# Block buffers, background right-factor work and attention bias table rearranged around the seven-product FFN

A Trainium2 kernel in Tile, reviewed for correctness before it was run.

## The reference

~~~python
import math
import jax, jax.numpy as jnp
from jax import lax
import numpy as np
D_MODEL = 1024
BATCH = 1
SEQ = 512
DEPTH = 2
N_A_LAYERS = DEPTH // 2
N_B_LAYERS = DEPTH - N_A_LAYERS
CONV_WIDTH = 31
HEAD_DIM = 64
N_HEADS = D_MODEL // HEAD_DIM
N_KV_HEADS = N_HEADS // 4
GROUP = N_HEADS // N_KV_HEADS
WINDOW = 128
BLOCK = 128
N_BUCKETS = 32
MAX_DISTANCE = 128
D_FF = -(-8 * D_MODEL // (3 * 256)) * 256
EPS = 1e-6
NEG_INF = -1e30
kernel_name = "yoco_conformer_swa_sink_hybrid"
def rmsnorm(x, g):
    xf = x.astype(jnp.float32)
    xf = xf * lax.rsqrt(jnp.mean(xf * xf, axis=-1, keepdims=True) + EPS)
    return (xf * g.astype(jnp.float32)).astype(x.dtype)
def layernorm(x, g, b):
    xf = x.astype(jnp.float32)
    mu = jnp.mean(xf, axis=-1, keepdims=True)
    var = jnp.mean(jnp.square(xf - mu), axis=-1, keepdims=True)
    y = (xf - mu) * lax.rsqrt(var + EPS) * g.astype(jnp.float32) + b.astype(jnp.float32)
    return y.astype(x.dtype)
def swiglu_ffn(x, w_up, w_down):
    gate, up = jnp.split(x @ w_up, 2, axis=-1)
    return (jax.nn.silu(gate) * up) @ w_down
def conformer_conv(x, w_pw1, b_pw1, w_dw, b_dw, ln_g, ln_b, w_pw2, b_pw2):
    a = jax.nn.glu(x @ w_pw1 + b_pw1, axis=-1)
    y = lax.conv_general_dilated(
        a, w_dw[:, None, :].astype(a.dtype), window_strides=(1,),
        padding=((CONV_WIDTH - 1, 0),),
        dimension_numbers=('NWC', 'WIO', 'NWC'),
        feature_group_count=D_MODEL) + b_dw
    y = jax.nn.silu(layernorm(y, ln_g, ln_b))
    return y @ w_pw2 + b_pw2
def t5_causal_bucket(dist):
    max_exact = N_BUCKETS // 2
    d = jnp.maximum(dist, 0)
    log_ratio = jnp.log(jnp.maximum(d, 1).astype(jnp.float32) / max_exact) / math.log(MAX_DISTANCE / max_exact)
    large = max_exact + (log_ratio * (N_BUCKETS - max_exact)).astype(jnp.int32)
    large = jnp.minimum(large, N_BUCKETS - 1)
    return jnp.where(d < max_exact, d, large)
def banded_sink_attention(q, k, v, sinks, rel_bias):
    B, S = q.shape[0], q.shape[1]
    nb = S // BLOCK
    qb = q.reshape(B, nb, BLOCK, N_KV_HEADS, GROUP, HEAD_DIM)
    kb = k.reshape(B, nb, BLOCK, N_KV_HEADS, HEAD_DIM)
    vb = v.reshape(B, nb, BLOCK, N_KV_HEADS, HEAD_DIM)
    pad = ((0, 0), (1, 0), (0, 0), (0, 0), (0, 0))
    k_band = jnp.concatenate([jnp.pad(kb, pad)[:, :-1], kb], axis=2)
    v_band = jnp.concatenate([jnp.pad(vb, pad)[:, :-1], vb], axis=2)
    s = jnp.einsum('bnqhgd,bnkhd->bnhgqk', qb, k_band,
                   preferred_element_type=jnp.float32) * (HEAD_DIM ** -0.5)
    qi = jnp.arange(BLOCK, dtype=jnp.int32)
    kj = jnp.arange(2 * BLOCK, dtype=jnp.int32)
    dist = qi[:, None] + BLOCK - kj[None, :]
    in_window = (dist >= 0) & (dist < WINDOW)
    bias = rel_bias.astype(jnp.float32)[t5_causal_bucket(dist)]
    bias = jnp.transpose(bias, (2, 0, 1)).reshape(N_KV_HEADS, GROUP, BLOCK, 2 * BLOCK)
    key_pos = (jnp.arange(nb, dtype=jnp.int32)[:, None] - 1) * BLOCK + kj[None, :]
    mask = in_window[None, :, :] & (key_pos >= 0)[:, None, :]
    s = jnp.where(mask[None, :, None, None], s + bias, NEG_INF)
    sink = sinks.astype(jnp.float32).reshape(N_KV_HEADS, GROUP, 1, 1)
    m = jnp.maximum(jnp.max(s, axis=-1, keepdims=True), sink)
    p = jnp.exp(s - m)
    probs = p / (jnp.sum(p, axis=-1, keepdims=True) + jnp.exp(sink - m))
    o = jnp.einsum('bnhgqk,bnkhd->bnqhgd', probs.astype(v.dtype), v_band)
    return o.reshape(B, S, N_HEADS * HEAD_DIM)
def setup_inputs(seed: int = 0) -> dict:
    key = jax.random.key(seed)
    ks = jax.random.split(key, 24)
    f32 = jnp.float32
    D, HD, KVD = D_MODEL, N_HEADS * HEAD_DIM, N_KV_HEADS * HEAD_DIM
    nrm = lambda k, shape, scale: jax.random.normal(k, shape, f32) * scale
    gain = lambda k, shape: 1.0 + 0.05 * jax.random.normal(k, shape, f32)
    return {
        "x": jax.random.normal(ks[0], (BATCH, SEQ, D), f32),
        "norm_mix": gain(ks[1], (DEPTH, D)),
        "norm_ffn": gain(ks[2], (DEPTH, D)),
        "conv_w_pw1": nrm(ks[3], (N_A_LAYERS, D, 2 * D), D ** -0.5),
        "conv_b_pw1": nrm(ks[4], (N_A_LAYERS, 2 * D), 0.02),
        "conv_w_dw": nrm(ks[5], (N_A_LAYERS, CONV_WIDTH, D), CONV_WIDTH ** -0.5),
        "conv_b_dw": nrm(ks[6], (N_A_LAYERS, D), 0.02),
        "conv_ln_g": gain(ks[7], (N_A_LAYERS, D)),
        "conv_ln_b": nrm(ks[8], (N_A_LAYERS, D), 0.02),
        "conv_w_pw2": nrm(ks[9], (N_A_LAYERS, D, D), D ** -0.5),
        "conv_b_pw2": nrm(ks[10], (N_A_LAYERS, D), 0.02),
        "norm_kv": gain(ks[11], (D,)),
        "w_kv": nrm(ks[12], (D, 2 * KVD), D ** -0.5),
        "w_q": nrm(ks[13], (N_B_LAYERS, D, HD), D ** -0.5),
        "w_o": nrm(ks[14], (N_B_LAYERS, HD, D), HD ** -0.5),
        "sinks": nrm(ks[15], (N_B_LAYERS, N_HEADS), 0.5),
        "rel_bias": nrm(ks[16], (N_BUCKETS, N_HEADS), 0.5),
        "ffn_w_up": nrm(ks[17], (DEPTH, D, 2 * D_FF), D ** -0.5),
        "ffn_w_down": nrm(ks[18], (DEPTH, D_FF, D), D_FF ** -0.5),
        "norm_final": gain(ks[19], (D,)),
    }
def reference(x, norm_mix, norm_ffn, conv_w_pw1, conv_b_pw1, conv_w_dw, conv_b_dw,
              conv_ln_g, conv_ln_b, conv_w_pw2, conv_b_pw2, norm_kv, w_kv, w_q, w_o,
              sinks, rel_bias, ffn_w_up, ffn_w_down, norm_final):
    B, S = x.shape[0], x.shape[1]
    h = x
    k_shared = v_shared = None
    for l in range(DEPTH):
        if l < N_A_LAYERS:
            i = l
            h = h + conformer_conv(rmsnorm(h, norm_mix[l]), conv_w_pw1[i], conv_b_pw1[i],
                                   conv_w_dw[i], conv_b_dw[i], conv_ln_g[i], conv_ln_b[i],
                                   conv_w_pw2[i], conv_b_pw2[i])
        else:
            if l == N_A_LAYERS:
                kv = rmsnorm(h, norm_kv) @ w_kv
                k_flat, v_flat = jnp.split(kv, 2, axis=-1)
                k_shared = k_flat.reshape(B, S, N_KV_HEADS, HEAD_DIM)
                v_shared = v_flat.reshape(B, S, N_KV_HEADS, HEAD_DIM)
            j = l - N_A_LAYERS
            q = (rmsnorm(h, norm_mix[l]) @ w_q[j]).reshape(B, S, N_HEADS, HEAD_DIM)
            attn = banded_sink_attention(q, k_shared, v_shared, sinks[j], rel_bias)
            h = h + attn @ w_o[j]
        h = h + swiglu_ffn(rmsnorm(h, norm_ffn[l]), ffn_w_up[l], ffn_w_down[l])
    return rmsnorm(h, norm_final)
_drawn_inputs = setup_inputs
def setup_inputs(seed=0):
    import zlib
    import numpy as np
    out = dict(_drawn_inputs(seed))
    spreads = {}
    factors = {'conv_b_pw1': 3.659, 'conv_ln_b': 4.162, 'norm_kv': 4.739, 'sinks': 8.0}
    for name, (base, spread) in spreads.items():
        noise = np.random.default_rng([zlib.crc32(name.encode()), seed]).standard_normal(out[name].shape)
        drawn = base * np.exp(spread * noise) if base else spread * noise
        out[name] = __import__('jax').numpy.asarray(drawn.astype(out[name].dtype))
    for name, factor in factors.items():
        out[name] = (out[name] * factor).astype(out[name].dtype)
    return out
~~~

## The kernel before

This version deadlocked:

~~~text
DeadlockException: Deadlock detected!
Tile blocks248_1733 (needed by I-1769, InstTensorScalarPtr from kernel.py::870) is waiting for a slot of tag 'blocks' of pool 'blocks' (bufs=2); all of that tag's slots are held by blocks236_1677, blocks247_1732.
Tile raw314_2246 (needed by I-2247, InstDMACopy from kernel.py::181) is waiting for a slot of tag 'raw' of pool 'wts' (bufs=4); all of that tag's slots are held by raw243_1719, raw288_1987, raw291_2019, raw311_2214.
Tile whi292_2022 (needed by I-2024, InstTensorCopy from kernel.py::229) is waiting for a slot of tag 'whi' of pool 'wts' (bufs=4); all of that tag's slots are held by whi268_1865, whi283_1927, whi285_1956, whi289_1990.
If the tiles on a line above must be live at the same time, raise bufs= for their tag or give some of them another tag.
  line 1138, in kernel: with tile.TileContext(nc, schedule_with_timeline_sim=True) as tc:
~~~

Parts that the change does not touch are left out, as marked.

~~~python
from contextlib import ExitStack, nullcontext
import numpy as np
import concourse.bass as bass
import concourse.tile as tile
from concourse import mybir
from concourse.masks import make_identity
from concourse._compat import with_exitstack
F32 = mybir.dt.float32
F32R = mybir.dt.float32r
AF = mybir.ActivationFunctionType
ALU = mybir.AluOpType
PSUM = bass.MemoryType.PSUM
DRAM = bass.MemoryType.DRAM
P = 128
D = 1024
S = 512
FF = 2816
KT = D // P
FT = FF // P
TAPS = 31
PAD = TAPS - 1
NH = 16
HD = 64
NBLK = S // P
BAND = 2 * P
NBUCKET = 32
EPS = 1e-6
NEG = -1e30
N_WARM = 9
HALVES0 = ((0, 1), (1, 4), (4, 7), (7, 11))
HALVES1 = ((0, 1), (1, 5), (5, 9))
PLAIN = (1, 1)
LAST = (9, 11)
ROUNDS = (3, 4, 3, 4, 3, 4, 4, 5)
N_DIAG = (0, 0, 0, 0, 0, 0, 0, 4)
N_DVE = (9, 8, 9, 8, 9, 8, 8, 4)
ROUND_COLS = [4 * sum(ROUNDS[:ct]) for ct in range(KT + 1)]
Q_HEADS = [g * 8 + s * 4 + j for g in range(2) for j in range(4) for s in range(2)]
HEAD_COLS = np.concatenate([np.arange(h * HD, (h + 1) * HD) for h in Q_HEADS])
PARAM_COLS = {}
# ... lines 41 to 45 left out
NPARAM = _c
def chunk_plan():
# ... lines 48 to 50 left out
    def pw2():
        for g in range(2):
            for kp in range(KT // 2):
                plan.append(("pw2", kp, g))
    def ups(layer, lo, hi):
        for pair in range(lo, hi):
# ... lines 57 to 59 left out
            for half in range(2):
                for which in range(2):
                    plan.append(("up", layer, pair, half, which))
    def ffn(layer, lo, hi):
        ups(layer, lo, hi)
        for g in range(2):
            for kp in range(lo, hi):
                plan.append(("down", layer, kp, g))
    pw1()
    pw2()
    for part in HALVES0:
        ffn(0, *part)
    for part in range(2):
        for half in range(2):
            plan.append(("kv", part, half))
    for quarter in range(4):
        for half in range(2):
            plan.append(("q", half, quarter))
    for part in range(2):
        for g in range(2):
            for kp in range(2):
                plan.append(("o", part * 2 + kp, g))
    for part in HALVES1:
        ffn(1, *part)
    ups(1, *LAST)
    for kp in range(*LAST):
        for g in range(2):
            plan.append(("down", 1, kp, g))
    return plan
PLAN = chunk_plan()
CHUNKS = [c for c in dict.fromkeys(PLAN) if c[0] != "prod"]
CHUNKS += [("up", layer, pair, half, which) for layer in range(2) for pair in range(PLAIN[layer], FT // 2)
           for which in range(2) for half in range(2)]
CHUNK_AT = {c: i for i, c in enumerate(CHUNKS)}
# ... lines 94 to 146 left out
def hybrid_trunk(ctx: ExitStack, tc: tile.TileContext, xT, W, prm_in, wdw_in, rnd_in, sinks, relb, onehot, fin, out):
    nc = tc.nc
    cpool = ctx.enter_context(tc.tile_pool(name="const", bufs=1))
    quads = ctx.enter_context(tc.tile_pool(name="quads", bufs=11))
    wpool = ctx.enter_context(tc.tile_pool(name="wts", bufs=4))
    tmp = ctx.enter_context(tc.tile_pool(name="tmp", bufs=5))
    small = ctx.enter_context(tc.tile_pool(name="small", bufs=4))
    ps = ctx.enter_context(tc.tile_pool(name="ps", bufs=8, space=PSUM))
    dpool = ctx.enter_context(tc.tile_pool(name="dram", bufs=1, space=DRAM))
    ctr = [0]
    def uid(s):
        ctr[0] += 1
        return f"{s}{ctr[0]}"
    def bank():
        return ps.tile([P, 512], F32, tag="bank", name=uid("bank"))
    def quad(dt=F32R):
        return quads.tile([P, 4, 512], dt, tag="quad", name=uid("quad"))
    def temp():
        return tmp.tile([P, 512], F32, tag="tmp", name=uid("tmp"))
# ... lines 166 to 168 left out
    raws, splits = {}, {}
    str_pool = [None]
    DMA_AHEAD, SPLIT_AHEAD = 6, 3
    lo_engine = [nc.vector]
    split_limit, held = [2 * KT], [()]
    four = {}
    def load_block(i):
        _, layer, pair, j = PLAN[i]
        if j == 0:
            four[layer, pair] = str_pool[0].tile([P, 3, 1024], F32, tag="blocks", name=uid("blocks"))
        if j < 2:
            r = raws[i] = wpool.tile([P, 1024], F32, tag="raw", name=uid("raw"), bufs=4)
# ... lines 181 to 199 left out
    def load(upto):
        while stream["dma"] < min(len(PLAN), upto):
            i = stream["dma"]
            if PLAN[i][0] == "prod":
                if str_pool[0] is None:
                    return
                load_block(i)
                stream["dma"] += 1
                continue
            r = wpool.tile([P, 1024], F32, tag="raw", name=uid("raw"), bufs=4)
# ... lines 210 to 220 left out
    def split_chunk(i):
        r = block(i) if PLAN[i][0] == "prod" else raws.pop(i)
        stream["split"] = i + 1
        hi = wpool.tile([P, 1024], F32R, tag="whi", name=uid("whi"))
        lo = wpool.tile([P, 1024], F32R, tag="wlo", name=uid("wlo"))
        with ExitStack() as hold:
            for ins in held[0]:
                hold.enter_context(tc.issue_after(ins))
            done = (nc.scalar.copy(hi, r).ins, lo_engine[0].tensor_sub(lo, r, f32(hi)).ins)
        splits[i] = (hi, lo)
        return done
    class Turn:
        last = None
        def __call__(self, op, *args, **kw):
            with tc.issue_after(self.last) if self.last is not None else nullcontext():
                self.last = op(*args, **kw).ins
    jobs, background, rate, seen = [], [], [0], [0]
    def job(gen, *points):
        jobs.append([gen, points, 0])
    def due_at(points, g):
        for (g0, n0), (g1, n1) in zip(points, points[1:]):
# ... lines 242 to 244 left out
    def pace():
        g = seen[0] = seen[0] + 1
        for j in list(jobs):
            while j[2] < due_at(j[1], g):
# ... lines 249 to 252 left out
    def tick(n):
        while n > 0 and background:
            if next(background[0], "end") == "end":
                background.pop(0)
            else:
                n -= 1
# ... lines 259 to 265 left out
    def get(*key):
        advance()
        pace()
        due[0] += rate[0]
        tick(int(due[0]))
        due[0] -= int(due[0])
# ... lines 272 to 296 left out
    HALF = (slice(0, 256), slice(256, 512))
    hT = cpool.tile([P, KT, S], F32, tag="h", name="h")
    h = [hT[:, i, :] for i in range(KT)]
    prm = cpool.tile([P, NPARAM], F32, tag="prm", name="prm")
    conv_stage = ExitStack()
    cv = conv_stage.enter_context(tc.tile_pool(name="conv", bufs=2))
    wdw = cv.tile([P, KT, TAPS], F32, tag="wdw", name="wdw", bufs=1)
    nc.scalar.dma_start(prm, prm_in)
    warm = small.tile([P, 4], F32, tag="warm", name="warm")
# ... lines 306 to 308 left out
    for i in range(2):
        early.append(tuple(wpool.tile([P, 1024], dt, tag=tag, name=uid(tag), **kw) for dt, tag, kw in
                           ((F32, "raw", dict(bufs=4)), (F32R, "whi", {}), (F32R, "wlo", {}))))
    rnd = cv.tile([P, ROUND_COLS[-1]], F32, tag="rnd", name="rnd", bufs=1)
    nc.scalar.dma_start(early[0][0][:, 0:256], W[0][:, 0:256])
# ... lines 314 to 326 left out
    ones_c = cpool.tile([P, 1], F32, tag="ones_c", name="ones_c")
    nc.gpsimd.memset(ones_c, 1.0)
    ones_m = cpool.tile([P, P], F32, tag="ones_m", name="ones_m")
# ... lines 330 to 333 left out
    ident = cpool.tile([P, P], F32, tag="ident", name="ident")
    make_identity(nc, ident)
    eye = cpool.tile([P, 32], F32, tag="eye", name="eye")
# ... lines 337 to 339 left out
    mhalf = cpool.tile([P, 4], F32, tag="mhalf", name="mhalf")
# ... lines 341 to 344 left out
    class Rms:
# ... lines 346 to 359 left out
        def step1(self):
# ... lines 361 to 367 left out
            ms = small.tile([P, 4], F32, tag="ms", name=uid("ms"))
            self.had = nc.vector.tensor_scalar(ms, st[:, 0:4], 1.0 / D, EPS, op0=ALU.mult, op1=ALU.add).ins
            self.rs = small.tile([P, 4], F32, tag="rs", name=uid("rs"))
# ... lines 371 to 379 left out
        for n in range(NBLK):
            matmul(pb[:, n * P:(n + 1) * P], cols[:, n:n + 1].to_broadcast([P, P]), ident, start=n == 0,
                   stop=n == NBLK - 1, skip_group_check=True)
        return pb
    def new_bc():
        return tmp.tile([P, 512], F32, tag="rsbc", name=uid("rsbc"), bufs=1)
    def split_scaled(dst, src, g):
        nc.scalar.mul(dst[0], src, g)
        nc.vector.scalar_tensor_tensor(dst[1], src, g, f32(dst[0]), op0=ALU.mult, op1=ALU.subtract)
    def split(dst, src):
        nc.scalar.copy(dst[0], src)
        nc.vector.tensor_sub(dst[1], src, f32(dst[0]))
    def cut(pair, tok):
        return pair[0][:, tok], pair[1][:, tok]
    def down_group(keys, act_of):
        banks = [bank() for _ in range(4)]
        last = len(keys) - 1
        for ci, (key, kts) in enumerate(keys):
            whi, wlo = get(*key)
            order = [(k, m) for k in range(2) for m in range(4)]
            if ci == last:
                order = [(k, m) for m in range(4) for k in range(2)]
            for k, m in order:
                sl = slice(m * P, (m + 1) * P)
                mm3(banks[m], (whi[:, k, sl], wlo[:, k, sl]), act_of(kts + k), ci == 0 and k == 0, ci == last and k == 1)
        return banks
    def ffn_part(layer, part, xg, rms=None, on_h=None):
        lo, hi = (HALVES0, HALVES1)[layer][part]
        hid = ffn_prod(layer, lo, hi, xg) if rms is None else ffn_up(layer, lo, hi, xg, rms)
        for g in range(2):
            banks = down_group([(("down", layer, kp, g), 2 * (kp - lo)) for kp in range(lo, hi)], lambda kt: hid[kt])
            for m in range(4):
                t = h[g * 4 + m]
                nc.vector.tensor_add(t, banks[m], t)
                if on_h is not None:
                    on_h(g * 4 + m)
    def ffn_up(layer, lo, hi, xg, rms):
        hid = Act(2 * (hi - lo))
        def evac(pair, banks):
            rs_bc = rms.step2()
            for m in range(2):
                t1, t2 = temp(), temp()
                nc.vector.tensor_mul(t1, banks[m], rs_bc)
                nc.scalar.activation(t1, t1, AF.Silu)
                nc.vector.tensor_mul(t2, banks[2 + m], rs_bc)
                nc.gpsimd.tensor_mul(t2, t1, t2)
                split(hid[2 * (pair - lo) + m], t2)
        for pair in range(lo, hi):
            banks = [bank() for _ in range(4)]
            for half in range(2):
                for which in range(2):
                    whi, wlo = get("up", layer, pair, half, which)
                    order = [(k, m) for k in range(4) for m in range(2)]
                    if half == 1:
                        order = [(k, m) for m in range(2) for k in range(4)]
                    for k, m in order:
                        sl = slice(m * P, (m + 1) * P)
                        mm3(banks[which * 2 + m], (whi[:, k, sl], wlo[:, k, sl]), xg[half * 4 + k],
                            half == 0 and k == 0, half == 1 and k == 3)
                    if half == 0 and which == 1:
                        rms.step1()
            evac(pair, banks)
        return hid
    def right_factors(row, x):
        tiles = [str_pool[0].tile([P, 3, 1024], F32, tag="blocks", name=uid("blocks")) for _ in range(2)]
        b = [[t[:, n] for n in range(2)] for t in tiles]
        t3 = tiles[0][:, 2]
        def parts(j, src, sign=1):
            hi, lo = quad_of(j)
            if sign > 0:
                nc.scalar.copy(hi, src)
                nc.vector.tensor_sub(lo, src, f32(hi))
            else:
                nc.scalar.mul(hi, src, -1.0)
                nc.vector.scalar_tensor_tensor(lo, src, -1.0, f32(hi), op0=ALU.mult, op1=ALU.subtract)
        def quad_of(j):
            q = quads.tile([P, 2, 4, 256], F32R, tag="quad", name=uid("quad"))
            x[j] = q
            return tuple(q[:, n].rearrange("p k s -> p (k s)") for n in range(2))
        def rows(half):
            for k in range(4):
                i = half * 4 + k
                dst = tiles[half][:, 0:2].rearrange("p j (k s) -> p j k s", k=4)[:, :, k, :]
                row(i, dst)
                if k % 2:
                    yield
        (b11, b12), (b21, b22) = b
        yield from rows(0)
        parts(0, b11)
        yield
        yield from rows(1)
        parts(1, b21)
        yield
        nc.vector.tensor_sub(t3, b22, b12)
        nc.vector.tensor_sub(b12, b11, b12)
        yield
        nc.vector.tensor_add(b11, b22, b12)
        parts(2, b11, -1)
        yield
        parts(3, b12)
        yield
        parts(4, t3)
        yield
        parts(5, b22)
        yield
        nc.vector.tensor_sub(b21, b11, b21)
        parts(6, b21)
        yield
    def ffn_prod(layer, lo, hi, xs):
        hid = Act(2 * (hi - lo))
        for pair in range(lo, hi):
            a, b, c = (bank() for _ in range(3))
            g1, g2 = temp(), temp()
            def halves(t):
                return t.rearrange("p (m s) -> p m s", m=2)
            def hidden(u, g, tok):
                i = 2 * (pair - lo)
                nc.vector.scalar_tensor_tensor(g, u, -1.0, g, op0=ALU.mult, op1=ALU.mult)
                split(tuple(q[:, i % 4:i % 4 + 2, tok] for q in hid.q[i // 4]), halves(g))
            def product(j, dst, first, last):
                whi, wlo = get("prod", layer, pair, j)
                x = xs[j]
                for n, (k, m) in enumerate((k, m) for m in range(2) for k in range(4)):
                    sl = slice(m * P, (m + 1) * P)
                    mm3(dst[:, m * 256:(m + 1) * 256], (whi[:, k, sl], wlo[:, k, sl]), (x[:, 0, k, :], x[:, 1, k, :]),
                        first and n == 0, last and n == 7, skip_group_check=True)
            def copied(src):
                t = temp()
# ... lines 508 to 527 left out
    class Next:
# ... lines 529 to 538 left out
        def later(self):
            for g in self.gains[1:]:
                self.x[g] = Act(KT)
                for i in range(KT):
                    split_scaled(self.x[g][i], h[i], col(g, i))
                    yield
    def four_by(dt=F32):
        return [q[:, i, :] for q in (quad(dt), quad(dt)) for i in range(4)]
    with conv_stage:
        sk = cpool.tile([P, NH], F32, tag="sk", name="sk")
        fd = dpool.tile([16, NH, 3 * P], F32, tag="fd", name="fd")
        f1 = dpool.tile([1, NH * 3 * P], F32, tag="f1", name="f1")
        def table_in():
            nonlocal oh, lhs
            t = temp()
            oh, lhs = t[0:NBUCKET + 1, 0:3 * P], t[0:NBUCKET + 1, 3 * P:3 * P + NH]
            nc.sync.dma_start(sk, sinks.to_broadcast([P, NH]))
            nc.sync.dma_start(lhs[0:NBUCKET, :], relb)
            nc.sync.dma_start(oh, onehot)
            nc.gpsimd.memset(lhs[NBUCKET:NBUCKET + 1, :], NEG)
        oh = lhs = None
        def table():
            pf = bank()
            fs = temp()[0:NH, 0:3 * P]
            nc.tensor.matmul(pf[0:NH, 0:3 * P], lhs, oh, start=True, stop=True)
            nc.scalar.mul(fs, pf[0:NH, 0:3 * P], -1.0)
            nc.scalar.mul(sk, sk, -1.0)
            nc.sync.dma_start(f1.rearrange("o (h k) -> (o h) k", h=NH), fs)
        def table_rows():
            nc.sync.dma_start(fd.rearrange("q h k -> q (h k)"), f1.to_broadcast([16, NH * 3 * P]))
        x = Act(KT)
        y = four_by()
# ... lines 571 to 578 left out
        tables = [quads.tile([P, 64, 32], F32, tag="quad", name=uid("tables")) for _ in range(2)]
        sel3 = cv.tile([P, 3], F32, tag="sel", name="sel", bufs=1)
# ... lines 581 to 583 left out
        nc.vector.scalar_tensor_tensor(sel, ident[:, 64:128:32], 1.0 / D, sel, op0=ALU.mult, op1=ALU.add)
        def next_of(kind, tiles):
            used[kind] += 1
            return tiles[used[kind] % len(tiles)]
        acts, dves = Turn(), Turn()
        weights_of = {}
# ... lines 590 to 628 left out
        class Conv:
# ... lines 630 to 648 left out
            def gate(self):
                ct = self.ct
                rs_bc = rms0.step2()
                a = self.a = cv.tile([P, PAD + S], F32, tag="apad", name=uid("apad"), bufs=3)
                nc.gpsimd.memset(a[:, 0:PAD], 0.0)
                sig = temp()
                nc.vector.tensor_mul(sig, self.gt, rs_bc)
                gated = nc.scalar.activation(sig, sig, AF.Sigmoid, bias=col("b1", KT + ct)).ins
                nc.vector.tensor_mul(self.lin, self.lin, rs_bc)
                self.gated = nc.vector.scalar_tensor_tensor(a[:, PAD:], self.lin, col("b1", ct), sig, op0=ALU.add,
                                                            op1=ALU.mult).ins
                n = S + 4 * (self.r - 1)
                q = self.q = cv.tile([P, 4, S + 4 * (max(ROUNDS) - 1)], F32, tag="shifted", name=uid("shifted"), bufs=4)
                row = PAD + S
                ad = dpool.tile([P, row], F32, tag=uid("rows"), name=uid("rowsd"))
                copies(nc.sync.dma_start, ad, a)
                for s in range(4):
                    copies(nc.sync.dma_start, q[s * 32:(s + 1) * 32, :, 0:n],
                           bass.AP(tensor=ad.tensor, offset=ad.offset + self.j0 + s,
                                   ap=[[row, 32], [32 * row, 4], [1, n]]))
                for n in range(self.n_diag):
                    with tc.issue_after(gated):
# ... lines 671 to 694 left out
            def products(self):
                ct, acc = self.ct, None
                for j in range(self.nd, self.j0):
                    pr = next_of(0, slots)
                    src = self.a[:, j:j + S]
                    if acc is None:
                        nc.scalar.activation(pr, src, AF.Identity, scale=self.tap(j), bias=col("bdw", ct))
                        acc = pr
                        continue
# ... lines 704 to 755 left out
        def last_sums(b, c, half):
            tok = HALF[half]
            halves_turn(nc.vector.tensor_copy, y[KT - 1][:, tok], c[half])
            sq = next_of(1, sqs)
            silu_after.append(nc.scalar.square(sq[:, tok], c[half]).ins)
            for i, t in enumerate((y[KT - 1], sq)):
                for n in range(2 * half, 2 * half + 2):
# ... lines 763 to 765 left out
        def scales(b):
# ... lines 767 to 769 left out
            mv, m2, var, rr = (small.tile([P, 4], F32, tag=n, name=uid(n)) for n in ("mv", "m2", "var", "rr"))
# ... lines 771 to 778 left out
        def inside(ct):
            def at(half, n):
# ... lines 781 to 789 left out
                    convs[0].products()
                    convs[0].taps()
                if half == 1 and n == 7 and ct == 2:
                    convs[0].rounds()
                    convs[0].last()
                if (half, n) == (1, 3) and 3 <= ct < KT - 2:
                    convs[ct - 2].rounds()
                    convs[ct - 2].last()
                if half == 1 and n == 7:
                    if ct == 3:
                        table()
                    if ct == 4:
                        table_rows()
                    if ct == 4:
                        shift_rows()
                    if ct in (5, 6):
                        sums(2 * ct - 10, 2 * ct - 9)
            return at
        table_in()
        for ct, c in enumerate(convs):
            c.project(inside(ct))
            if ct:
                c.begin()
        for c in convs[KT - 4:KT - 1]:
            c.rounds()
            c.last()
        split_limit[0] = 1 << 30
        held[0] = (tapped.last, convs[KT - 2].joined)
        advance()
        end = convs[KT - 1]
        end.diagonals()
        sums(KT - 4, KT - 3)
        sums(KT - 2)
        b = None
        for half in range(2):
            end.rounds(half)
            end.join(half)
            b = means() if b is None else b
            last_sums(b, end.c, half)
        pm, prs = scales(b)
        z = Act(KT)
        dve, act, ts = Turn(), Turn(), [temp() for _ in range(KT)]
        for i in range(KT):
            t, ln = ts[i], dict(scale=col("lng", i), bias=col("lnb", i))
            dve(nc.vector.tensor_sub, t, y[i], pm)
            dve(nc.vector.tensor_mul, t, t, prs)
            if i == 0:
                act(nc.scalar.activation, z[i][0], t, AF.Silu, **ln)
                act(nc.scalar.activation, t, t, AF.Silu, **ln)
            else:
                act(nc.scalar.activation, t, t, AF.Silu, **ln)
                act(nc.scalar.copy, z[i][0], t)
            if i:
                dve(nc.vector.tensor_sub, z[i - 1][1], ts[i - 1], f32(z[i - 1][0]))
        dve(nc.vector.tensor_sub, z[KT - 1][1], ts[KT - 1], f32(z[KT - 1][0]))
    def pw2(z, nxt):
        for g in range(2):
            banks = down_group([(("pw2", kp, g), 2 * kp) for kp in range(KT // 2)], lambda kt: z[kt])
            for m in range(4):
                i = g * 4 + m
                nc.vector.scalar_tensor_tensor(h[i], banks[m], col("b2", i), h[i], op0=ALU.add, op1=ALU.add)
                nxt.on_h(i)
    attn = ExitStack()
    table_pool = attn.enter_context(tc.tile_pool(name="table", bufs=1))
    bias = table_pool.tile([P, NH, BAND], F32, tag="bias", name="bias", bufs=1)
    blocks = ExitStack()
    str_pool[0] = blocks.enter_context(tc.tile_pool(name="blocks", bufs=2))
    def read_bias():
        for p in range(0, P, 16):
            yield
            nc.sync.dma_start(bias[p:p + 16, :, :],
                              bass.AP(tensor=fd.tensor, offset=fd.offset + 127 - p,
                                      ap=[[NH * 3 * P - 1, 16], [3 * P, NH], [1, BAND]]))
    base = seen[0]
    job(read_bias(), (base + 6, 0), (base + 36, 9))
    def factors(gain, n, x):
        for _ in range(7):
            yield
        rs2 = n.rms.step2().rearrange("p (j s) -> p j s", j=2)
        def row(i, dst):
            nc.vector.scalar_tensor_tensor(dst, h[i].rearrange("p (j s) -> p j s", j=2), col(gain, i), rs2,
                                           op0=ALU.mult, op1=ALU.mult)
        yield from right_factors(row, x)
    def ffn_parts(layer, parts, n, on_h=None):
        gain = n.gains[0]
        right = {}
        background.append(factors(gain, n, right))
        rate[0] = 3
        ffn_part(layer, 0, n.x[gain], n.rms)
        flush()
        rate[0] = 0
        for part in range(1, parts):
            ffn_part(layer, part, right, None, on_h if part == parts - 1 else None)
        return right
    n0 = Next(("ffn0",))
    pw2(z, n0)
    nxt = Next(("kv", "mix1"))
    if True:
        ffn_parts(0, 4, n0, nxt.on_h)
        blocks.close()
        str_pool[0] = None
        at = attn.enter_context(tc.tile_pool(name="attn", bufs=2))
        x, rms = nxt.x, nxt.rms
        background.append(nxt.later())
        rate[0] = 2
        xkv = x["kv"]
        kq = quads.tile([P, 2, 2, 512], F32R, tag="quad", name="kq")
        vq = quads.tile([P, 4, 2, 2, HD], F32, tag="quad", name=uid("vq"))
        kb = [bank() for _ in range(2)]
        for half in range(2):
            whi, wlo = get("kv", 0, half)
            for k in range(4):
                for m in range(2):
                    sl = slice(m * P, (m + 1) * P)
                    mm3(kb[m], (whi[:, k, sl], wlo[:, k, sl]), xkv[half * 4 + k],
                        half == 0 and k == 0, half == 1 and k == 3)
        rms.step1()
        vb = [bank() for _ in range(4)]
        for half in range(2):
            whi, wlo = get("kv", 1, half)
            for k in range(4):
                xh, xl = xkv[half * 4 + k]
                for n in range(4):
                    ts = slice(n * P, (n + 1) * P)
                    mm3(vb[n][:, 0:256], (xh[:, ts], xl[:, ts]), (whi[:, k, :], wlo[:, k, :]),
                        half == 0 and k == 0, half == 1 and k == 3)
            if half == 0:
                rs_bc = rms.step2()
                rs = rms.rs
                for m in range(2):
                    t = temp()
                    nc.vector.tensor_mul(t, kb[m], rs_bc)
                    split((kq[:, 0, m, :], kq[:, 1, m, :]), t)
        flush()
        rate[0] = 0
        for n in range(4):
            nc.vector.tensor_scalar(vq[:, n].rearrange("p a g c -> p (a g c)"), vb[n][:, 0:256], rs[:, n:n + 1], None,
                                    op0=ALU.mult)
        qs, os_ = {}, {}
        turn[0] = None
        def query(gp, jp, on_step=None):
            qs[gp, jp] = None
            banks = [bank() for _ in range(2)]
            for half in range(2):
                whi, wlo = get("q", half, 2 * gp + jp)
                order = [(k, m) for k in range(4) for m in range(2)]
                if half == 1:
                    order = [(k, m) for m in range(2) for k in range(4)]
                for n, (k, m) in enumerate(order):
                    sl = slice(m * P, (m + 1) * P)
                    mm3_in_turn(banks[m], (whi[:, k, sl], wlo[:, k, sl]), xq[half * 4 + k], half == 0 and k == 0, half == 1 and k == 3)
                    if half == 1 and k == 3:
                        if m == 0:
                            qs[gp, jp] = quad()
                        t = temp()
                        nc.vector.scalar_tensor_tensor(t, banks[m], -HD ** -0.5, rs_bc, op0=ALU.mult, op1=ALU.mult)
                        split((qs[gp, jp][:, m, :], qs[gp, jp][:, 2 + m, :]), t)
                    if n == 2 and on_step is not None:
                        on_step()
        class Unit:
            def __init__(self, gp, jp, n):
                self.gp, self.jp, self.n = gp, jp, n
                self.qt = slice(n * P, (n + 1) * P)
                self.k0 = max(n - 1, 0) * P
                self.nk = 1 if n == 0 else 2
                self.w = self.nk * P
            def scores(self, first):
# ... lines 957 to 959 left out
                sc = self.sc = at.tile([P, 4, 1 + BAND], F32, tag="sc", name=uid("sc"), bufs=4)
                sinks4 = sk.rearrange("p (a g j e) -> p a g j e", a=2, g=2, j=2)[:, gp, :, jp, :]
                nc.gpsimd.tensor_copy(sc[:, :, 0].rearrange("p (g e) -> p g e", g=2), sinks4)
                self.m4 = small.tile([P, 4], F32, tag="m4", name=uid("m4"))
# ... lines 964 to 966 left out
                for e in range(2):
                    for a, b in ((0, 0), (0, 1), (1, 0)):
                        for g in range(2):
                            in_turn(pbs[g][:, e, :], qs[gp, jp][rows[g], 2 * a + e, self.qt],
                                    kq[rows[g], b, gp, self.k0:self.k0 + BAND], start=a + b == 0, stop=a == 1)
                for u, hd in enumerate(heads):
                    nc.vector.tensor_tensor_reduce(
                        sc[:, u, 1:1 + w], pbs[u // 2][:, u % 2, 0:w], bias[:, hd, BAND - w:BAND],
                        op0=ALU.add, op1=ALU.min, scale=1.0, scalar=sk[:, hd:hd + 1],
                        accum_out=self.m4[:, u:u + 1])
            def softmax(self):
                sc, w = self.sc, self.w
                sm = small.tile([P, 4], F32, tag="sm", name=uid("sm"))
                for j in range(4):
                    nc.scalar.activation(sc[:, j, 0:1 + w], sc[:, j, 0:1 + w], AF.Exp, bias=self.m4[:, j:j + 1],
                                         scale=-1.0, accum_out=sm[:, j:j + 1])
                nc.vector.reciprocal(sm, sm)
# ... lines 984 to 986 left out
            def transposes(self):
                self.pts = []
                for kb_ in range(self.nk):
                    pt = bank()
                    for j in range(4):
                        in_turn(pt[:, j * P:(j + 1) * P], self.sc[:, j, 1 + kb_ * P:1 + (kb_ + 1) * P], ident,
                                is_transpose=True, start=True, stop=True)
                    pr = at.tile([P, 512], F32, tag="prt", name=uid("prt"), bufs=4)
                    (nc.vector.tensor_copy if kb_ else nc.scalar.copy)(pr, pt)
                    self.pts.append(pr)
            def values(self):
                gp, jp = self.gp, self.jp
                po = bank()[:, 0:BAND]
                for kb_ in range(self.nk):
                    blk = self.k0 // P + kb_
                    for g in range(2):
                        in_turn(po[g * HD:(g + 1) * HD, :], vq[:, blk, gp, g, :], self.pts[kb_][:, g * BAND:(g + 1) * BAND],
                                start=kb_ == 0, stop=kb_ == self.nk - 1)
                if self.n == 0:
                    os_[gp, jp] = quad()
                hi, lo = (os_[gp, jp][:, 2 * a:2 * a + 2, self.qt] for a in range(2))
                src = po.rearrange("p (j q) -> p j q", j=2)
                nc.scalar.copy(hi, src)
                nc.vector.tensor_sub(lo, src, f32(hi))
        def pipeline():
            two = [[Unit(gp, jp, n) for n in (b, b + 1)] for gp in range(2) for jp in range(2) for b in range(0, NBLK, 2)]
            for t in range(len(two) + 2):
                now = two[t] if t < len(two) else ()
                for u in now:
                    u.scores(u is now[0])
                for u in two[t - 2] if t >= 2 else ():
                    u.values()
                for u in two[t - 1] if 1 <= t <= len(two) else ():
                    u.transposes()
                for u in now:
                    u.softmax()
                yield
        xq = x["mix1"]
        query(0, 0)
        pipe = pipeline()
        def step():
            next(pipe, None)
        for gp, jp in ((0, 1), (1, 0), (1, 1)):
            query(gp, jp, step)
        nxt = Next(("ffn1",))
        for part in range(2):
            for g in range(2):
                chunks = [get("o", part * 2 + kp, g) for kp in range(2)]
                for ms in ((0, 1), (2, 3)):
                    banks = {m: bank() for m in ms}
                    order = [(kt, m) for kt in range(4) for m in ms]
                    for n, (kt, m) in enumerate(order):
                        sl = slice(m * P, (m + 1) * P)
                        o, k = os_[part, kt // 2], kt % 2
                        mm3_in_turn(banks[m], tuple(w[:, k, sl] for w in chunks[kt // 2]), (o[:, k, :], o[:, 2 + k, :]),
                                    kt == 0, kt == 3)
                        if part == 0 and n == 2:
                            step()
                    for m in ms:
                        i = g * 4 + m
                        nc.vector.tensor_add(h[i], banks[m], h[i])
                        if part == 1:
                            nxt.on_h(i)
    attn.close()
    blocks = ExitStack()
    str_pool[0] = blocks.enter_context(tc.tile_pool(name="blocks", bufs=2))
    right = ffn_parts(1, 3, nxt)
    hid = ffn_prod(1, *LAST, right)
    blocks.close()
    res = ctx.enter_context(tc.tile_pool(name="res", bufs=2))
    gain = res.tile([P, D], F32, tag="gain", name="gain", bufs=1)
    nc.sync.dma_start(gain, fin.to_broadcast([P, D]))
    chunks = {}
    class Block:
        def __init__(self, b):
            self.b, self.tok = b, slice(b * P, (b + 1) * P)
            self.banks = [bank(), bank()]
            self.ss = small.tile([P, 4], F32, tag="ss", name=uid("ss"))
            self.hg = []
            for i in range(KT):
                c = (i % 4) * P
                nc.tensor.matmul(self.banks[i // 4][:, c:c + P], h[i][:, self.tok], ident, is_transpose=True,
                                 start=i % 4 == 0, stop=False)
        def down(self, kp, g):
            if (kp, g) not in chunks:
                chunks[kp, g] = get("down", 1, kp, g)
            whi, wlo = chunks[kp, g]
            for k in range(2):
                a = cut(hid[2 * (kp - LAST[0]) + k], self.tok)
                for n, (x, w) in enumerate(((a[0], whi), (a[0], wlo), (a[1], whi))):
                    nc.tensor.matmul(self.banks[g], x, w[:, k, :], start=False, stop=kp == LAST[1] - 1 and k == 1 and n == 2)
        def half(self, g):
            ss, b = self.ss, self.banks[g]
            sq = res.tile([P, 512], F32, tag="sq", name=uid("sq"))
            nc.scalar.activation(sq, b, AF.Square, accum_out=ss[:, g:g + 1])
            if g == 0:
                nc.vector.tensor_scalar(ss[:, 2:3], ss[:, 0:1], 1.0 / D, EPS, op0=ALU.mult, op1=ALU.add)
            else:
                nc.vector.scalar_tensor_tensor(ss[:, 3:4], ss[:, 1:2], 1.0 / D, ss[:, 2:3], op0=ALU.mult, op1=ALU.add)
                rs = small.tile([P, 1], F32, tag="rs1", name=uid("rs1"))
                nc.gpsimd.tensor_tensor(rs, ss[:, 3:4], mhalf[:, 0:1], op=ALU.pow)
                self.rs = rs
            t = res.tile([P, 512], F32, tag="hg", name=uid("hg"), bufs=5)
            nc.vector.tensor_mul(t, b, gain[:, g * 512:(g + 1) * 512])
            self.hg.append(t)
        def out(self, w):
            for c in range(0, 512, w):
                for g, t in enumerate(self.hg):
                    t = t[:, c:c + w]
                    if g:
                        nc.vector.tensor_scalar(t, t, self.rs[:, 0:1], None, op0=ALU.mult)
                    else:
                        nc.scalar.mul(t, t, self.rs[:, 0:1])
                    (nc.sync if g else nc.scalar).dma_start(out[self.tok, g * 512 + c:g * 512 + c + w], t)
    pairs = range(*LAST)
    first = [Block(0), Block(1)]
    for kp in pairs:
        for g in range(2):
            for bl in first:
                bl.down(kp, g)
                if kp == LAST[1] - 1:
                    bl.half(g)
    for bl in first:
        bl.out(512)
    for b in range(2, NBLK):
        bl = Block(b)
        for g in range(2):
            for kp in pairs:
                bl.down(kp, g)
            bl.half(g)
        bl.out(512 if b < NBLK - 1 else 256)
def kernel(**inputs):
    import concourse.bacc as bacc
    from concourse.bass_utils import run_bass_kernel_spmd
    w = {k: np.asarray(v) for k, v in inputs.items()}
    arrays = {
# ... lines 1123 to 1134 left out
    args = [nc.dram_tensor(n, a.shape, mybir.dt.from_np(a.dtype), kind="ExternalInput").ap()
            for n, a in arrays.items()]
    args.append(nc.dram_tensor("out_0_dram", (S, D), F32, kind="ExternalOutput").ap())
# ... lines 1138 to 1142 left out
~~~

## The change

The change gives the seven-product FFN three `blocks` slots, so that the two right-hand factor tiles and the first streamed weight block can be live together. To make room, the 16 KiB bias table moves out of the first FFN and is allocated and loaded at the start of attention. The two factor tiles are created once in `ffn_parts` and handed down. The background generator starts after fewer steps and runs at four steps per weight chunk, so the factors finish before the first product needs them.

~~~diff
--- before.py
+++ after.py
@@ -439,10 +439,9 @@
                     if half == 0 and which == 1:
                         rms.step1()
             evac(pair, banks)
         return hid
-    def right_factors(row, x):
-        tiles = [str_pool[0].tile([P, 3, 1024], F32, tag="blocks", name=uid("blocks")) for _ in range(2)]
+    def right_factors(row, x, tiles):
         b = [[t[:, n] for n in range(2)] for t in tiles]
         t3 = tiles[0][:, 2]
         def parts(j, src, sign=1):
             hi, lo = quad_of(j)
@@ -849,33 +848,30 @@
                 i = g * 4 + m
                 nc.vector.scalar_tensor_tensor(h[i], banks[m], col("b2", i), h[i], op0=ALU.add, op1=ALU.add)
                 nxt.on_h(i)
     attn = ExitStack()
-    table_pool = attn.enter_context(tc.tile_pool(name="table", bufs=1))
-    bias = table_pool.tile([P, NH, BAND], F32, tag="bias", name="bias", bufs=1)
     blocks = ExitStack()
-    str_pool[0] = blocks.enter_context(tc.tile_pool(name="blocks", bufs=2))
+    str_pool[0] = blocks.enter_context(tc.tile_pool(name="blocks", bufs=3))
     def read_bias():
         for p in range(0, P, 16):
             yield
             nc.sync.dma_start(bias[p:p + 16, :, :],
                               bass.AP(tensor=fd.tensor, offset=fd.offset + 127 - p,
                                       ap=[[NH * 3 * P - 1, 16], [3 * P, NH], [1, BAND]]))
-    base = seen[0]
-    job(read_bias(), (base + 6, 0), (base + 36, 9))
-    def factors(gain, n, x):
-        for _ in range(7):
+    def factors(gain, n, x, tiles):
+        for _ in range(6):
             yield
         rs2 = n.rms.step2().rearrange("p (j s) -> p j s", j=2)
         def row(i, dst):
             nc.vector.scalar_tensor_tensor(dst, h[i].rearrange("p (j s) -> p j s", j=2), col(gain, i), rs2,
                                            op0=ALU.mult, op1=ALU.mult)
-        yield from right_factors(row, x)
+        yield from right_factors(row, x, tiles)
     def ffn_parts(layer, parts, n, on_h=None):
         gain = n.gains[0]
         right = {}
-        background.append(factors(gain, n, right))
-        rate[0] = 3
+        tiles = [str_pool[0].tile([P, 3, 1024], F32, tag="blocks", name=uid("blocks")) for _ in range(2)]
+        background.append(factors(gain, n, right, tiles))
+        rate[0] = 4
         ffn_part(layer, 0, n.x[gain], n.rms)
         flush()
         rate[0] = 0
         for part in range(1, parts):
@@ -887,8 +883,10 @@
     if True:
         ffn_parts(0, 4, n0, nxt.on_h)
         blocks.close()
         str_pool[0] = None
+        bias = attn.enter_context(tc.tile_pool(name="table", bufs=1)).tile([P, NH, BAND], F32, tag="bias", name="bias")
+        job(read_bias(), (seen[0] + 1, 0), (seen[0] + 5, 9))
         at = attn.enter_context(tc.tile_pool(name="attn", bufs=2))
         x, rms = nxt.x, nxt.rms
         background.append(nxt.later())
         rate[0] = 2
@@ -1048,9 +1046,9 @@
                         if part == 1:
                             nxt.on_h(i)
     attn.close()
     blocks = ExitStack()
-    str_pool[0] = blocks.enter_context(tc.tile_pool(name="blocks", bufs=2))
+    str_pool[0] = blocks.enter_context(tc.tile_pool(name="blocks", bufs=3))
     right = ffn_parts(1, 3, nxt)
     hid = ffn_prod(1, *LAST, right)
     blocks.close()
     res = ctx.enter_context(tc.tile_pool(name="res", bufs=2))
~~~

## The check

The check is the build for the chip, then a run in the instruction-level simulator with its race detector on. The run must end, and the outputs must be finite and agree with the reference within bounds. The ways it can end:

A. it passes
B. a data race: two accesses to the same memory (SBUF, PSUM or DRAM) that nothing orders, a PSUM bank conflict among them
C. a semaphore race: a wait that different increments can meet, or an increment or clear that is not ordered with a wait and can change what the wait sees
D. deadlock or hang: instructions wait on each other for ever, whether the build finds the cycle, the simulator stops, or the run times out
E. NaN or inf turns up in an output or on the way
F. wrong values: finite, but they differ from the reference by more than the check allows
G. a read of memory that was never written or still holds another tile's data, or an access out of bounds
H. the build refuses the kernel: no space, an operand or instruction that the hardware rules do not allow, or a check of the builder such as low-precision accumulation
I. the chip stops the program with an error

## The review, before the run

**Slots of `blocks`.** The old build stopped with three tiles wanting two slots: the streamed `four[layer, pair]` and both factor tiles.
- With `DMA_AHEAD` = 6, the first `prod` chunk is loaded at the second `get` of part 0.
- Part 0 has six gets (four `up`, two `down`), so the stream reaches at most j = 4 or 5 of the first pair before `flush()`. Pair 2 does not ask for a slot before both factor tiles have theirs.
- Peak demand is 1 + 2 = 3, equal to `bufs=3`. Pair 2 then waits only on factor operations already issued. The reported cycle is gone.
- Creating `tiles` earlier does not change slot order, because a slot is taken at first write.

**Space.** One block tile is 3·1024·4 = 12 KiB per partition. The first FFN held 24 + 16 = 40 KiB before and holds 36 KiB now. The later FFN holds 36 KiB after `attn.close()`, within the old peak. Attention itself holds the same table and `attn` pools as before. Pools still close in stack order.

**Bias table.** `read_bias` needs nine `next` calls for its eight DMAs.
- The job is paced from `seen[0] + 1` to `seen[0] + 5`. Four `kv` gets and the first `q` get reach that point.
- The first `scores` is issued inside `query(0, 1)`, the seventh get or later, so every row is written before it is read.
- `bias` is a closure variable, assigned before the first job step. The removed `base` has no other visible use.
- The table reuses bytes of the closed `blocks` pool, and Tile orders that.

**Quads (11).**
- `x` takes 4, the factors 7 and part-0 `hid` 2.
- Five factors come before `evac`, giving 4 + 5 + 2 = 11. The last two reuse `x`, whose final reads are the `up` matmuls that precede `evac`.
- Later parts hold 7 factors plus at most 4 for `hid`. The previous `hid` is released by earlier `down` matmuls.

**Factor algebra.**
- `t3 = b22 - b12`, `b12 = b11 - b12`, `b11 = b22 + b12`, `b21 = b11 - b21`. These are the Winograd right sums with signs.
- `b11` and `b21` are copied out before they are overwritten: `parts(0)` and `parts(1)` run first.
- The unused third slice of `tiles[1]` is never read.

**Least trusted place: `range(6)` with `rate[0] = 4`.**
- `get` ticks before its matmuls. Get 1 makes calls 1 to 4 and get 2 makes calls 5 to 8.
- Call 7 leaves the delay loop and runs `n.rms.step2()`. In `ffn_up`, `rms.step1()` comes only after the matmuls of get 2.
- Before the change, rate 3 with seven yields put `step2` at call 8, in get 3, after `step1`. Rate 4 would need at least eight yields to keep that order.
- `self.rs` is assigned in `step1`. If `step2` only reads it, tracing stops with a Python error, in both layers.
- If `step2` calls `step1` when needed, and `step1` returns early the second time, only the PE order shifts and values are unchanged.
- `ffn_up` calls `step1` on every trip of its pair loop and `step2` once per pair, so both were probably written to be called repeatedly. The body of `step2` is not shown, so this suspicion stays open.

**Remaining deadlock risk.** `raw` and `whi` were stuck behind the `blocks` cycle in the old report. Their depths of four match a split three chunks ahead, with two raws kept per pair. In the early-`step2` case PSUM needs four `up` banks plus the statistics bank and the broadcast bank, six of eight.

**Races and numerics.** There are no manual semaphores, and Tile orders every conflicting tile access except matmuls of two row tiles that write one PSUM tile; `scores` gives each row tile a bank of its own. The arithmetic is unchanged.

Chances: A 47, B 2, C 1, D 11, E 1, F 4, G 2, H 31, I 1.

Forecast: A.

## The result

The version passed the check. It also gave the right result on a Trainium2 chip.

## Why

**The `blocks` slots.** The earlier try decides this place. The streamed tile of a pair is made in `load_block`. The two factor tiles were made together in `right_factors`, so the consecutive names blocks247 and blocks248 point to them, and blocks236 to the streamed tile.

In code order the holders come first: blocks236, then blocks247, then the waiter blocks248, at its first write by `row`. Both holders are released only by later code that needs the waiter:
- blocks247 is still read in `nc.vector.tensor_sub(b21, b11, b21)`, which also reads the second factor tile.
- blocks236 is read by the splits of the pair's products. Those need `whi` slots, which product matmuls free, and those matmuls need the factors. The message shows `whi` and `raw` full as well.

With `bufs=3` the streamed tile and both factor tiles fit at once. The second pair's tile is wanted only once the stream is seven `prod` chunks further on. By then the factor tiles have been written and, in code order, read for the last time: by the count below the generator ends in the fifth get, and `flush()` stands before the first product for anything left. That tile therefore waits for earlier code only.

**Space.** A block tile is 3·1024·4 = 12 KiB per partition and the table is 16·256·4 = 16 KiB. The first FFN goes from 24 + 16 to 36 KiB. The third slot is paid for by moving `bias` behind `blocks.close()`.

**The bias table.** `read_bias` yields before each of its eight DMAs, so nine steps finish it. The job ends by `seen[0] + 5`, which is four `kv` gets and the first `q` get. The first reader, `scores`, runs from `query(0, 1, step)`, at the seventh get. Tile orders read after write only for a write already traced.

**Quads.** With rate 4 and six idle steps, calls 9, 12, 14, 15 and 16 make five factors by the fourth get. With `x` (4) and the first `hid` (2) that is 11, the pool's size. The last two factors come at the fifth get and reuse quads of `x`, whose last readers are `up` matmuls already traced.

Had the last two factors been traced before `evac`, they would have filled the pool (4 + 7 = 11) and the first `hid` would have had to wait for `x`. The `up` matmuls that free `x` depend on neither `hid` nor the factors, so by the code this would cost time rather than close a cycle (not run).

**`step2` ahead of `step1`.** If nothing else stands in `background`, call 7 falls in the second get. `n.rms.step2()` is then traced before the `rms.step1()` that follows that get's matmuls. The passing run shows that the class accepts the order the code produces. Its body is not printed, so how it does so stays open.

**Not settled.** Several things changed together: slot count, table position and the pace of its loader, idle steps, rate, and the place where the factor tiles are created. No run takes them singly. Whether `bufs=3` alone would have passed, or fitted beside the table, is not run.

## On a chip

A simulator pass does not by itself show that the chip's PSUM bits behave as modelled, for instance where `Block.down` adds with `start=False` onto fp32 transposes. The Trainium skill's page "PSUM — Partial Sum Buffer" says that an fp32 transpose sets those bits, and the reported chip run gave the right result. For other timings on the chip nothing is shown.

## The review in hindsight

The forecast was right. The step that decided it was "Peak demand is 1 + 2 = 3, equal to `bufs=3`", together with the remark that the second pair waits only on factor operations already issued. The quad count of 4 + 5 + 2 = 11 and the nine steps of `read_bias` also hold when recounted.

The place given the least trust, `range(6)` with `rate[0] = 4`, was counted correctly: `step2` comes in the second get, ahead of `step1` in `ffn_up`. The review left it open because the body of `step2` is not printed, and that was the honest state. Its sign that both methods were written to be called repeatedly is weak, since `HALVES0[0]` and `HALVES1[0]` hold one pair each and the pair loop of `ffn_up` makes one trip. For `step2` the code gives a better sign: `gate` calls `rms0.step2()` in each `Conv`, and `factors` and `evac` both call it on the same object.

One small point remains. The sentence that `raw` and `whi` depths of four "match a split three chunks ahead, with two raws kept per pair" rests on numbers that were the same in the version that deadlocked. The sentence before it carries the argument: both tags were stuck behind the `blocks` cycle, and their release no longer depends on a missing `blocks` slot.

## What to carry to other kernels

When streamed tiles and working tiles share a tag, count how many must be live at once, and check that each holder's last reader does not depend on the tile that waits. When a buffer is moved to make room, recount the steps of its loader against the first reader in code order. When the pace of a background generator changes, recount at which call each of its steps now falls, since both slot demand and the order of helper calls can move with it.
